# A change to a kernel

A Trainium2 kernel in Tile for eight cores. Each change is traced through the code before it is run; then its result is given, and at the end why.

## The inputs

From the reference program:

~~~python
D_MODEL = 1024
BATCH = 1
SEQ = 1024
DEPTH = 1
SB_HEADS = 16
SB_HEAD_DIM = 64
SB_WIDTH = SB_HEADS * SB_HEAD_DIM
SB_BLOCK = 128
GLA_HEADS = 4
GLA_KEY_WIDTH = D_MODEL // 2
GLA_VALUE_WIDTH = D_MODEL
GLA_DK = GLA_KEY_WIDTH // GLA_HEADS
GLA_DV = GLA_VALUE_WIDTH // GLA_HEADS
GLA_GATE_RANK = 16
GLA_GATE_TAU = 16.0
GLA_CHUNK = 64
D_FF = -(-8 * D_MODEL // (3 * 256)) * 256
RMS_EPS = 1e-6
IN_SIZES = (SB_WIDTH, SB_WIDTH, SB_WIDTH,
            GLA_KEY_WIDTH, GLA_KEY_WIDTH, GLA_VALUE_WIDTH, GLA_VALUE_WIDTH, GLA_GATE_RANK,
            D_MODEL, D_MODEL)
IN_WIDTH = sum(IN_SIZES)
kernel_name = "hybrid_stickbreak_gla_gated_block"
_drawn_inputs = setup_float32
def setup_float32(seed: int = 0) -> dict:
    key = jax.random.key(0)
    ks = jax.random.split(key, 16)
    f32 = jnp.float32
    nrm = lambda k, shape, fan_in: jax.random.normal(k, shape, f32) * (fan_in ** -0.5)
    gain = lambda k, shape: 1.0 + 0.02 * jax.random.normal(k, shape, f32)
    return {
        "x": jax.random.normal(ks[0], (BATCH, SEQ, D_MODEL), f32),
        "norm1_g": gain(ks[1], (DEPTH, D_MODEL)),
        "w_in": nrm(ks[2], (DEPTH, D_MODEL, IN_WIDTH), D_MODEL),
        "sb_q_norm_g": gain(ks[3], (DEPTH, SB_HEAD_DIM)),
        "sb_k_norm_g": gain(ks[4], (DEPTH, SB_HEAD_DIM)),
        "gla_gate_w2": nrm(ks[5], (DEPTH, GLA_GATE_RANK, GLA_KEY_WIDTH), GLA_GATE_RANK),
        "gla_gate_b": 0.1 * jax.random.normal(ks[6], (DEPTH, GLA_KEY_WIDTH), f32),
        "gla_out_norm_g": gain(ks[7], (DEPTH, GLA_DV)),
        "w_branch_sb": nrm(ks[8], (DEPTH, SB_WIDTH, D_MODEL), SB_WIDTH),
        "w_branch_gla": nrm(ks[9], (DEPTH, GLA_VALUE_WIDTH, D_MODEL), GLA_VALUE_WIDTH),
        "w_out": nrm(ks[10], (DEPTH, D_MODEL, D_MODEL), D_MODEL),
        "norm2_g": gain(ks[11], (DEPTH, D_MODEL)),
        "w_ffn_gate": nrm(ks[12], (DEPTH, D_MODEL, D_FF), D_MODEL),
        "w_ffn_up": nrm(ks[13], (DEPTH, D_MODEL, D_FF), D_MODEL),
        "w_ffn_down": nrm(ks[14], (DEPTH, D_FF, D_MODEL), D_FF),
    }
def setup_float32(seed=0):
    import zlib
    import numpy as np
    out = dict(_drawn_inputs(seed))
    spreads = {}
    factors = {'norm1_g': 3.243,
     'sb_q_norm_g': 22.578,
     'sb_k_norm_g': 29.11,
     'gla_gate_b': 3.792,
     'gla_out_norm_g': 8.0,
     'norm2_g': 11.349}
    for name, (base, spread) in spreads.items():
        noise = np.random.default_rng([zlib.crc32(name.encode()), seed]).standard_normal(out[name].shape)
        drawn = base * np.exp(spread * noise) if base else spread * noise
        out[name] = __import__('jax').numpy.asarray(drawn.astype(out[name].dtype))
    for name, factor in factors.items():
        out[name] = (out[name] * factor).astype(out[name].dtype)
    return out
def setup_inputs():
    return {k: jnp.asarray(v).astype(jnp.bfloat16) for k, v in setup_float32(0).items()}
~~~

## The kernel

This version passes the check below.

~~~python
from contextlib import ExitStack
import concourse.bass as bass
from concourse import mybir
F32 = mybir.dt.float32
BF = mybir.dt.bfloat16
FP = mybir.dt.float16
AF = mybir.ActivationFunctionType
ALU = mybir.AluOpType
AX = mybir.AxisListType
GROUPS = [list(range(8))]
EPS = 1e-6
SB0 = 14336
OT = SB0 + 4 * 4096 + 3 * 2080 + 4 * 2048
HT = OT + 2048
CW = HT + 16384
SL = [CW + 18688 + 16384 * j for j in range(3)]
def input_shard_spec():
    four = ("core_a", "core_b")
    return {"gla_gate_w2": (None, None, four), "gla_gate_b": (None, four)}
def kernel(tc, ins, outs):
    nc = tc.nc
    out = outs[0]
    x = ins["x"][0]
    w_in = ins["w_in"][0].rearrange("(ko p) n -> p ko n", p=128)
    w_bsb = ins["w_branch_sb"][0].rearrange("(ko p) n -> p ko n", p=128)
    w_bgla = ins["w_branch_gla"][0].rearrange("(ko p) n -> p ko n", p=128)
    w_out = ins["w_out"][0].rearrange("(ko p) n -> p ko n", p=128)
    w_gate = ins["w_ffn_gate"][0].rearrange("(ko p) n -> p ko n", p=128)
    w_up = ins["w_ffn_up"][0].rearrange("(ko p) n -> p ko n", p=128)
    w_down = ins["w_ffn_down"][0].rearrange("(ko p) n -> p ko n", p=128)
    es = ExitStack()
    with es:
        pers = es.enter_context(tc.sbuf_pool(name="pers", bufs=1))
        big = es.enter_context(tc.sbuf_pool(name="big", bufs=1))
        KB = 1024
        ps = es.enter_context(tc.psum_pool(name="ps", bufs=1))
        def mm_ps():
            return ps.tile([128, 512], F32, name="mm", tag="mm", bufs=3)
        def z_ps():
            return ps.tile([128, 512], F32, name="z", tag="z", bufs=2)
        def tr_ps(dt):
            return ps.tile([128, 8, 128], dt, name="tr", tag="tr", bufs=2)
        def o_ps():
            return ps.tile([128, 512], F32, name="ops", tag="ops", bufs=1)
        ph1 = ExitStack()
        p1 = ph1.enter_context(tc.sbuf_pool(name="p1", bufs=1))
        def after(inst, prev):
            tc.add_manual_dep(inst.ins, prev.ins.name,
                              mybir.DependencyInfo(mybir.DependencyClass.NoSync, mybir.DependencyReason.DATA),
                              reason="act tables")
        pe = [None]
        def pinned(inst):
            if pe[0] is not None:
                after(inst, pe[0])
            pe[0] = inst
            return inst
        def mm(*a, **k):
            return pinned(nc.tensor.matmul(*a, **k))
        def tr(*a):
            return pinned(nc.tensor.transpose(*a))
        pid_s = nc.sync.partition_id()
        pid_g = nc.gpsimd.partition_id()
        ident_f = pers.tile([128, 128], FP, name="ident_f")
        ident_b = pers.tile([128, 128], BF, name="ident_b")
        ident_w = pers.tile([128, 128], F32, name="ident_w")
        ones = pers.tile([128, 128], F32, name="ones")
        nc.vector.memset(ones[:], 1.0)
        for idt in (ident_f, ident_b, ident_w):
            nc.gpsimd.affine_select(out=idt[:], in_=ones[:], pattern=[[-1, 128]], compare_op=ALU.is_equal,
                                    fill=0.0, base=0, channel_multiplier=1)
        nhalf = pers.tile([128, 16], F32, name="nhalf")
        nc.vector.memset(nhalf[:], -0.5)
        epst = pers.tile([128, 1], F32, name="epst")
        nc.vector.memset(epst[:], EPS)
        onesb = pers.tile([128, 1], BF, name="onesb")
        nc.vector.memset(onesb[:], 1.0)
        bones = pers.tile([128, 128], BF, name="bones")
        nc.vector.memset(bones[:], 0.0)
        for h in range(2):
            nc.vector.memset(bones[64 * h:64 * h + 64, 64 * h:64 * h + 64], 1.0)
        dmask = pers.tile([128, 32], F32, name="dmask")
        for b in range(4):
            nc.gpsimd.affine_select(out=dmask[32 * b:32 * b + 32, :], in_=ones[32 * b:32 * b + 32, 0:32],
                                    pattern=[[1, 32]], compare_op=ALU.is_ge, fill=0.0, base=0,
                                    channel_multiplier=-1)
        xts = []
        def load_x(b):
            xt = big.tile([128, 1024], BF, name="xt%d" % b, offset=2 * (b % 4) * KB)
            nc.sync.dma_start(out=xt[:], in_=x[b * 128:(b + 1) * 128, :])
            xts.append(xt)
        w_row = big.tile([128, 8, 400], BF, name="w_row", offset=CW)
        w_t = [big.tile([128, 8, 128], BF, name="w_t%d" % j, offset=CW + 6400 + 2048 * j) for j in range(6)]
        def col(dst, off):
            nc.sync.dma_start(out=dst, in_=w_in[:, :, bass.ds(off, 128)])
        load_x(0)
        g1 = pers.tile([128, 8], BF, name="g1")
        nc.scalar.dma_start(out=g1[:], in_=ins["norm1_g"][0].rearrange("(ko p) -> p ko", p=128))
        hd = pid_s // 2
        w_sk, w_sq, w_gk, w_gq, w_gs, w_gg = w_t
        load_x(1)
        col(w_row[:, :, 0:128], pid_s * 128 + 4096)
        nc.sync.dma_start(out=w_row[:, :, 128:144], in_=w_in[:, :, 6144:6160])
        load_x(2)
        load_x(3)
        col(w_row[:, :, 144:272], pid_s * 128 + 5120)
        col(w_row[:, :, 272:400], pid_s * 128 + 2048)
        col(w_sk[:], pid_s * 128 + 1024)
        col(w_sq[:], pid_s * 128)
        w2 = pers.tile([16, 128], BF, name="w2")
        nc.sync.dma_start(out=w2[:], in_=ins["gla_gate_w2"][0])
        gb = pers.tile([128, 1], BF, name="gb")
        nc.sync.dma_start(out=gb[:], in_=ins["gla_gate_b"][0].rearrange("(p o) -> p o", o=1))
        gqk = pers.tile([128, 2], BF, name="gqk")
        for j, nm in enumerate(("sb_q_norm_g", "sb_k_norm_g")):
            for h in range(2):
                nc.sync.dma_start(out=gqk[64 * h:64 * h + 64, j:j + 1],
                                    in_=ins[nm][0].rearrange("(p o) -> p o", o=1))
        gout = pers.tile([128, 128], BF, name="gout")
        half = pid_s % 2
        nc.sync.dma_start(out=gout[:], in_=ins["gla_out_norm_g"][0][bass.ds(half * 128, 128)].unsqueeze(0)
                            .to_broadcast([128, 128]))
        rmask = p1.tile([128, 4, 128], BF, name="rmask")
        nc.gpsimd.memset(rmask[:], 1.0)
        nc.gpsimd.memset(rmask[:, :, 0:1], 0.0)
        S = [p1.tile([128, 4, 128], BF, name="S%d" % hf) for hf in range(2)]
        for t in S:
            nc.gpsimd.memset(t[:], 0.0)
        ngb = pers.tile([128, 1], F32, name="ngb")
        nc.vector.tensor_scalar(out=ngb[:], in0=gb[:], scalar1=-1.0, scalar2=None, op0=ALU.mult)
        gsc = pers.tile([128, 1], F32, name="gsc")
        nc.vector.tensor_tensor(out=gsc[:], in0=gqk[:, 0:1], in1=gqk[:, 1:2], op=ALU.mult)
        nc.vector.tensor_scalar(out=gsc[:], in0=gsc[:], scalar1=0.125, scalar2=None, op0=ALU.mult)
        def rsqrt_mean(dst, ssum, n, w):
            a = nc.vector.tensor_scalar(out=dst, in0=ssum, scalar1=1.0 / n, scalar2=EPS, op0=ALU.mult, op1=ALU.add)
            nc.gpsimd.tensor_tensor(out=dst, in0=dst, in1=nhalf[:, 0:w], op=ALU.pow)
            return a
        hT = [big.tile([128, 8, 512], FP, name="hT%d" % hf, offset=HT + 8192 * hf) for hf in range(2)]
        gvlr, rsv = {}, {}
        scaled = []
        def norm_t(b):
            junk = big.tile([128, 1024], BF, name="junk", offset=12 * KB)
            ss = p1.tile([128, 1], F32, name="ss", tag="ss", bufs=2)
            nc.scalar.activation(out=junk[:], in_=xts[b][:], func=AF.Square, accum_out=ss[:])
            rs = p1.tile([128, 1], F32, name="rs", tag="rs", bufs=2)
            a = rsqrt_mean(rs[:], ss[:], 1024, 1)
            if scaled:
                after(a, scaled[-1])
            xn = big.tile([128, 1024], FP, name="xn", offset=(8 + 2 * (b % 2)) * KB)
            scaled.append(nc.vector.tensor_scalar(out=xn[:], in0=xts[b][:], scalar1=rs[:], scalar2=None,
                                                  op0=ALU.mult))
            tp = tr_ps(FP)
            for ko in range(8):
                tr(tp[:, ko, :], xn[:, ko * 128:(ko + 1) * 128], ident_f[:])
            nc.vector.tensor_tensor(out=hT[b // 4][:, :, b % 4 * 128:b % 4 * 128 + 128], in0=tp[:],
                                    in1=g1[:].unsqueeze(2).to_broadcast([128, 8, 128]), op=ALU.mult)
        def rows_a(b):
            pp = mm_ps()
            for ko in range(8):
                mm(pp[:, 0:144], lhsT=hT[b // 4][:, ko, b % 4 * 128:b % 4 * 128 + 128], rhs=w_row[:, ko, 0:144],
                   start=ko == 0, stop=ko == 7)
            gvlr[b] = p1.tile([128, 144], BF, name="gvlr", tag="gvlr", bufs=8)
            nc.scalar.activation(out=gvlr[b][:], in_=pp[:, 0:144], func=AF.Copy)
        def rows_b(b):
            pp = mm_ps()
            for ko in range(8):
                mm(pp[:, 0:256], lhsT=hT[b // 4][:, ko, b % 4 * 128:b % 4 * 128 + 128], rhs=w_row[:, ko, 144:400],
                   start=ko == 0, stop=ko == 7)
            rsv[b] = p1.tile([128, 256], FP, name="rsv", tag="rsv", bufs=8)
            nc.scalar.activation(out=rsv[b][:], in_=pp[:, 0:256], func=AF.Copy)
        flat = lambda t: t[:].rearrange("p a b -> p (a b)")
        def blkview(t, blk):
            return flat(t).rearrange("p (n l) -> p n l", l=blk)
        def t_proj(w, hf):
            pp = mm_ps()
            for ko in range(8):
                mm(pp[:], lhsT=w[:, ko, :], rhs=hT[hf][:, ko, :], start=ko == 0, stop=ko == 7)
            return pp
        def gla_gates(hf):
            tp = tr_ps(BF)
            for b in range(4):
                tr(tp[0:16, b, :], gvlr[4 * hf + b][:, 128:144], ident_b[:])
            lrT = p1.tile([16, 4, 128], BF, name="lrT%d" % hf)
            nc.scalar.activation(out=lrT[:], in_=tp[0:16, 0:4, :], func=AF.Copy)
            return lrT
        def gla_cum(hf, lrT, prev):
            pp = mm_ps()
            mm(pp[:], lhsT=w2[:], rhs=lrT[:], start=True, stop=True)
            sp = dtile()
            a = nc.scalar.activation(out=flat(sp), in_=pp[:], func=AF.Softplus, scale=-1.0, bias=ngb[:])
            if prev is not None:
                after(a, prev)
            cs = p1.tile([128, 4, 128], F32, name="cs%d" % hf)
            nc.vector.tensor_tensor_scan(out=flat(cs), data0=flat(rmask), data1=flat(sp), initial=0.0,
                                         op0=ALU.mult, op1=ALU.add)
            return cs, a
        def dtile():
            return p1.tile([128, 4, 128], F32, name="d", tag="d", bufs=4)
        sqT = [p1.tile([128, 4, 128], FP, name="sqT%d" % hf) for hf in range(2)]
        skT = [p1.tile([128, 4, 128], FP, name="skT%d" % hf) for hf in range(2)]
        nrq = [p1.tile([128, 4, 2], F32, name="nrq%d" % hf) for hf in range(2)]
        kps, sqs, qss = {}, {}, {}
        def sb_proj(hf, j):
            pp = t_proj((w_sk, w_sq)[j], hf)
            sq = sqs[j] = p1.tile([128, 512], BF, name="sqk", tag="sqk", bufs=2)
            nc.scalar.activation(out=sq[:], in_=pp[:], func=AF.Square)
            if j == 1:
                nc.vector.tensor_copy(out=flat(sqT[hf]), in_=pp[:])
            else:
                kps[hf] = dtile()
                nc.vector.tensor_scalar(out=flat(kps[hf]), in0=pp[:], scalar1=gsc[:], scalar2=None, op0=ALU.mult)
        def sb_sums(hf, j):
            if j == 0:
                qss[hf] = o_ps()
            qs = qss[hf]
            for b in range(4):
                mm(qs[:, 8 * j + 2 * b:8 * j + 2 * b + 2], lhsT=sqs[j][:, b * 128:(b + 1) * 128],
                   rhs=bones[:, 0:128:64], start=True, stop=True)
            r = p1.tile([128, 4, 2], F32, name="rk", tag="rks", bufs=2) if j == 0 else nrq[hf]
            rv = r[:].rearrange("p a b -> p (a b)")
            rsqrt_mean(rv, qs[:, 8 * j:8 * j + 8], 64, 8)
            if j == 1:
                nc.gpsimd.tensor_scalar(out=rv, in0=rv, scalar1=-1.0, scalar2=None, op0=ALU.mult)
                return
            rk = p1.tile([128, 4, 2, 64], FP, name="rk%d" % hf)
            nc.gpsimd.tensor_copy(out=rk[:], in_=r[:].unsqueeze(3).to_broadcast([128, 4, 2, 64]))
            return rk
        def sb_keys(hf, rk, kp):
            bc = mm_ps()
            for b in range(4):
                mm(bc[:, b * 128:(b + 1) * 128], lhsT=rk[:, b].rearrange("p h d -> p (h d)"),
                   rhs=ident_f[:], start=True, stop=True)
            nc.vector.tensor_tensor(out=flat(skT[hf]), in0=flat(kp), in1=bc[:], op=ALU.mult)
        def gla_exps(hf, cs, prev):
            def diff(blk, pos, eng):
                d = dtile()
                v = blkview(cs, blk)
                eng.tensor_tensor(out=blkview(d, blk), in0=v,
                                  in1=v[:, :, pos:pos + 1].to_broadcast([128, 512 // blk, blk]), op=ALU.subtract)
                return d
            def expo(out_, in_, sc):
                a = nc.scalar.activation(out=out_, in_=in_, func=AF.Exp, scale=sc)
                after(a, prev)
                return a
            T = lambda nm: p1.tile([128, 4, 128], BF, name="%s%d" % (nm, hf))
            r = {}
            for blk, eng in ((128, nc.gpsimd), (64, nc.vector)):
                h = blk // 2
                d = diff(blk, h - 1, eng)
                e = T("kq%d_" % blk)
                expo(blkview(e, blk)[:, :, 0:h], blkview(d, blk)[:, :, 0:h], 1.0 / 16)
                expo(blkview(e, blk)[:, :, h:blk], blkview(d, blk)[:, :, h:blk], -1.0 / 16)
                r[blk] = e
            d = diff(32, 15, nc.vector)
            nc.vector.tensor_scalar(out=flat(d), in0=flat(d), scalar1=1280.0, scalar2=-1280.0, op0=ALU.min, op1=ALU.max)
            r["kD"], r["qD"], r["qi"], r["kl"] = T("kD"), T("qD"), T("qi"), T("kl")
            expo(r["kD"][:], d[:], 1.0 / 16)
            expo(r["qD"][:], d[:], -1.0 / 16)
            expo(r["qi"][:], cs[:], -1.0 / 16)
            d = diff(128, 127, nc.gpsimd)
            expo(r["kl"][:], d[:], 1.0 / 16)
            r["dec"] = p1.tile([128, 4, 1], F32, name="dec%d" % hf)
            return r, expo(r["dec"][:], cs[:, :, 127:128], -1.0 / 16)
        def gla_proj(hf, j):
            t = p1.tile([128, 4, 128], BF, name="gkq%d" % j, tag="gkq%d" % j, bufs=2)
            pp = t_proj((w_gk, w_gq)[j], hf)
            nc.scalar.activation(out=flat(t), in_=pp[:], func=AF.Copy, scale=(1.0, 128.0 ** -0.5)[j])
            return t
        def gla_prod(hf, r, kT, qT):
            for blk in (128, 64):
                h = blk // 2
                ev = blkview(r[blk], blk)
                for src, sl in ((kT, slice(0, h)), (qT, slice(h, blk))):
                    nc.vector.tensor_tensor(out=ev[:, :, sl], in0=ev[:, :, sl], in1=blkview(src, blk)[:, :, sl],
                                            op=ALU.mult)
            for e, src in (("kD", kT), ("qD", qT), ("qi", qT), ("kl", kT)):
                nc.vector.tensor_tensor(out=r[e][:], in0=r[e][:], in1=src[:], op=ALU.mult)
        osend = p1.tile([128, 8, 386], BF, name="osend")
        og = pers.tile([128, 8, 386], BF, name="og")
        oall = pers.tile([128, 8, 128], FP, name="oall")
        ss8 = pers.tile([128, 8], F32, name="ss8")
        st = {}
        state = [None]
        def gla_scores(hf, r):
            Sh = S[hf]
            kq64, kq32, kD, qD = r[128], r[64], r["kD"], r["qD"]
            s64 = mm_ps()
            for c in range(4):
                mm(s64[0:64, c * 64:(c + 1) * 64], lhsT=kq64[:, c, 0:64], rhs=kq64[:, c, 64:128],
                                 start=True, stop=True)
            nc.scalar.activation(out=Sh[0:64, :, 64:128], in_=s64[0:64, 0:256].rearrange("p (c i) -> p c i", c=4),
                                 func=AF.Copy)
            s32 = mm_ps()
            for c in range(4):
                for hh in range(2):
                    o0 = 64 * hh
                    mm(s32[o0:o0 + 32, c * 32:(c + 1) * 32], lhsT=kq32[:, c, o0:o0 + 32],
                                     rhs=kq32[:, c, o0 + 32:o0 + 64], start=True, stop=True)
            for hh in range(2):
                o0 = 64 * hh
                nc.scalar.activation(out=Sh[o0:o0 + 32, :, o0 + 32:o0 + 64],
                                     in_=s32[o0:o0 + 32, 0:128].rearrange("p (c i) -> p c i", c=4), func=AF.Copy)
            sD = mm_ps()
            for c in range(4):
                for b in range(4):
                    mm(sD[32 * b:32 * b + 32, c * 32:(c + 1) * 32], lhsT=kD[:, c, 32 * b:32 * b + 32],
                                     rhs=qD[:, c, 32 * b:32 * b + 32], start=True, stop=True,
                                     tile_position=(0, 32 * b))
            for b in range(4):
                sl = slice(32 * b, 32 * b + 32)
                nc.vector.tensor_tensor(out=Sh[sl, :, sl], in0=sD[sl, 0:128].rearrange("p (c i) -> p c i", c=4),
                                        in1=dmask[sl].unsqueeze(1).to_broadcast([32, 4, 32]), op=ALU.mult)
        def gla_state(hf, r):
            tp = tr_ps(BF)
            for c in range(4):
                tr(tp[:, c, :], r["kl"][:, c, :], ident_b[:])
            klr = p1.tile([128, 4, 128], BF, name="klr", tag="klr", bufs=2)
            nc.scalar.activation(out=klr[:], in_=tp[:, 0:4, :], func=AF.Copy)
            return klr
        def gla_update(hf, r, klr):
            up = mm_ps()
            for c in range(4 if hf == 0 else 3):
                mm(up[:, c * 128:(c + 1) * 128], lhsT=klr[:, c, :], rhs=gvlr[4 * hf + c][:, 0:128],
                                 start=True, stop=True)
            us = p1.tile([128, 4, 128], F32, name="us", tag="us", bufs=1)
            nu = 4 if hf == 0 else 3
            nc.scalar.activation(out=us[:, 0:nu, :], in_=up[:].rearrange("p (c i) -> p c i", c=4)[:, 0:nu, :], func=AF.Copy)
            for c in range(nu):
                sb = p1.tile([128, 128], BF, name="stb", tag="stb", bufs=7)
                if state[0] is None:
                    cur = us[:, c, :]
                else:
                    t = p1.tile([128, 128], F32, name="state", tag="state", bufs=2)
                    nc.gpsimd.tensor_scalar(out=t[:], in0=state[0], scalar1=r["dec"][:, c, :], scalar2=None, op0=ALU.mult)
                    nc.gpsimd.tensor_tensor(out=t[:], in0=t[:], in1=us[:, c, :], op=ALU.add)
                    cur = t[:]
                nc.gpsimd.tensor_copy(out=sb[:], in_=cur)
                st[4 * hf + c] = sb
                state[0] = cur
        def gla_silu(hf, prev):
            sr = p1.tile([128, 4, 128], BF, name="sr", tag="sr", bufs=2)
            for b in range(4):
                rr = rsv[4 * hf + b][:, 0:128]
                a = nc.scalar.activation(out=sr[:, b, :], in_=rr, func=AF.Sigmoid)
                after(a, prev)
                nc.gpsimd.tensor_tensor(out=sr[:, b, :], in0=sr[:, b, :], in1=rr, op=ALU.mult)
            nc.gpsimd.tensor_tensor(out=sr[:], in0=sr[:], in1=gout[:].unsqueeze(1).to_broadcast([128, 4, 128]),
                                    op=ALU.mult)
            return sr, a
        def gla_out(hf, r, sr):
            op = mm_ps()
            for c4 in range(4):
                c = 4 * hf + c4
                dst = op[:, c4 * 128:(c4 + 1) * 128]
                mm(dst, lhsT=S[hf][:, c4, :], rhs=gvlr[c][:, 0:128], start=True, stop=c == 0)
                if c > 0:
                    mm(dst, lhsT=r["qi"][:, c4, :], rhs=st[c - 1][:], start=False, stop=True)
            cl = slice(4 * hf, 4 * hf + 4)
            osq = p1.tile([128, 4, 128], BF, name="osq", tag="sqk", bufs=2)
            opv = op[:].rearrange("p (c i) -> p c i", c=4)
            nc.scalar.activation(out=osq[:], in_=opv, func=AF.Square)
            ob = p1.tile([128, 4, 128], BF, name="ob", tag="ob", bufs=1)
            nc.scalar.activation(out=ob[:], in_=opv, func=AF.Copy)
            nc.gpsimd.tensor_tensor(out=osend[:, cl, 0:128], in0=ob[:], in1=sr[:], op=ALU.mult)
            nc.vector.tensor_reduce(out=ss8[:, cl], in_=osq[:], axis=AX.X, op=ALU.add)
            nc.vector.tensor_copy(out=osend[:, cl, 128], in_=ss8[:, cl])
            nc.vector.tensor_tensor(out=osend[:, cl, 129], in0=ss8[:, cl], in1=osend[:, cl, 128], op=ALU.subtract)
        def gates(j, hf, prev):
            pp = t_proj((w_gg, w_gs)[j], hf)
            a = nc.scalar.activation(out=osend[:, 4 * hf:4 * hf + 4, 130 + 128 * j:258 + 128 * j],
                                     in_=pp[:].rearrange("p (c i) -> p c i", c=4), func=AF.Sigmoid)
            after(a, prev)
            return a
        oT = big.tile([128, 8, 128], FP, name="oT", offset=OT)
        cnt = 0
        ws, wTs = {}, {}
        PO = SB0 + 4 * 4096
        TO = PO + 3 * 2080
        nbs = {}
        def sb_z(i, c, prev):
            nonlocal cnt
            W = 128 * (i + 1)
            if c == 0:
                nbs[i] = [(big.tile([128, 1024], F32, name="nb", offset=SB0 + 4096 * ((cnt + h) % 4)), cnt + h)
                          for h in range(2)]
                cnt += 2
            c0 = 512 * c
            wc = min(512, W - c0)
            zs = [z_ps(), z_ps()]
            for h in range(2):
                hp = slice(64 * h, 64 * h + 64)
                mm(zs[h][:, 0:wc], lhsT=sqT[i // 4][hp, i % 4, :], rhs=skT[c][hp, 0:wc // 128, :],
                   start=True, stop=True)
            for h in range(2):
                a = nc.scalar.activation(out=nbs[i][h][0][:, c0:c0 + wc], in_=zs[h][:, 0:wc], func=AF.Sigmoid,
                                         scale=nrq[i // 4][:, i % 4, h:h + 1])
                after(a, prev)
            if c0 + wc < W:
                return a
            for h in range(2):
                nb, n = nbs[i][h]
                nc.gpsimd.affine_select(out=nb[:, W - 128:W], in_=nb[:, W - 128:W], pattern=[[-1, 128]],
                                        compare_op=ALU.is_gt, fill=1.0, base=0, channel_multiplier=1)
                P = big.tile([128, 1025], FP, name="P", offset=PO + 2080 * (n % 3))
                nc.vector.memset(P[:, W:W + 1], 1.0)
                rev = nb[:, 0:W][:, ::-1]
                nc.vector.tensor_tensor_scan(out=P[:, 0:W][:, ::-1], data0=rev, data1=rev, initial=1.0,
                                             op0=ALU.mult, op1=ALU.min)
                w = big.tile([128, 1024], FP, name="w", offset=2048 * (n % 4))
                nc.vector.tensor_tensor(out=w[:, 0:W], in0=P[:, 1:W + 1], in1=P[:, 0:W], op=ALU.subtract)
                ws[i, h] = (w, n)
            return a
        def sb_b(i):
            for h in range(2):
                w, n = ws[i, h]
                tp = tr_ps(FP)
                for j in range(i + 1):
                    tr(tp[:, j, :], w[:, j * 128:(j + 1) * 128], ident_f[:])
                wT = wTs[i, h] = big.tile([128, 8, 128], FP, name="wT", offset=TO + 2048 * (n % 4))
                nc.scalar.activation(out=wT[:, 0:i + 1, :], in_=tp[:, 0:i + 1, :], func=AF.Copy)
        def sb_c(i):
            op = o_ps()
            for j in range(i + 1):
                for h in range(2):
                    mm(op[64 * h:64 * h + 64, 0:128], lhsT=rsv[j][:, 128 + 64 * h:192 + 64 * h],
                       rhs=wTs[i, h][:, j, :], start=j == 0, stop=j == i)
            nc.scalar.activation(out=oT[:, i, :], in_=op[:, 0:128], func=AF.Copy)
        norm_t(0)
        norm_t(1)
        rows_a(0)
        norm_t(2)
        rows_a(1)
        norm_t(3)
        rows_a(2)
        rows_a(3)
        rows_b(0)
        lr0 = gla_gates(0)
        rows_b(1)
        cs0, sp0 = gla_cum(0, lr0, None)
        rows_b(2)
        rows_b(3)
        load_x(4)
        load_x(5)
        col(w_gk[:], hd * 128 + 3584)
        col(w_gq[:], hd * 128 + 3072)
        load_x(6)
        load_x(7)
        col(w_gg[:], pid_s * 128 + 7184)
        col(w_gs[:], pid_s * 128 + 6160)
        g2 = pers.tile([128, 8], BF, name="g2")
        nc.sync.dma_start(out=g2[:], in_=ins["norm2_g"][0].rearrange("(ko p) -> p ko", p=128))
        xo = pers.tile([128, 1024], BF, name="xo")
        nc.sync.dma_start(out=xo[:], in_=x[bass.ds(pid_s * 128, 128), :])
        sb_proj(0, 0)
        g0, e0 = gla_exps(0, cs0, sp0)
        sb_proj(0, 1)
        rk0 = sb_sums(0, 0)
        kT0 = gla_proj(0, 0)
        sb_sums(0, 1)
        qT0 = gla_proj(0, 1)
        gla_prod(0, g0, kT0, qT0)
        norm_t(4)
        norm_t(5)
        rows_a(4)
        sb_keys(0, rk0, kps[0])
        rows_b(4)
        norm_t(6)
        rows_a(5)
        gla_scores(0, g0)
        rows_b(5)
        sb_z(1, 0, e0)
        norm_t(7)
        rows_a(6)
        sb_z(3, 0, e0)
        klr0 = gla_state(0, g0)
        rows_b(6)
        sb_z(2, 0, e0)
        rows_a(7)
        sb_b(1)
        lr1 = gla_gates(1)
        sb_z(0, 0, e0)
        gla_update(0, g0, klr0)
        rows_b(7)
        sr0, early = gla_silu(0, e0)
        cs1, sp1 = gla_cum(1, lr1, early)
        sb_proj(1, 0)
        sb_b(3)
        rk1 = sb_sums(1, 0)
        sb_proj(1, 1)
        g1x, e1 = gla_exps(1, cs1, sp1)
        sb_b(2)
        kT1 = gla_proj(1, 0)
        sb_sums(1, 1)
        sb_c(1)
        sb_b(0)
        sb_keys(1, rk1, kps[1])
        sb_c(3)
        qT1 = gla_proj(1, 1)
        sb_z(7, 0, e1)
        sb_c(2)
        gla_out(0, g0, sr0)
        sb_z(7, 1, e1)
        gla_prod(1, g1x, kT1, qT1)
        sb_c(0)
        sr1, _ = gla_silu(1, e1)
        gates(0, 0, e1)
        sb_z(6, 0, e1)
        gla_scores(1, g1x)
        klr1 = gla_state(1, g1x)
        sb_z(6, 1, e1)
        gates(0, 1, e1)
        gla_update(1, g1x, klr1)
        sb_z(5, 0, e1)
        gates(1, 0, e1)
        sb_z(5, 1, e1)
        sb_b(7)
        gates(1, 1, e1)
        sb_c(7)
        gla_out(1, g1x, sr1)
        sb_z(4, 0, e1)
        sb_b(6)
        sb_z(4, 1, e1)
        sb_c(6)
        with tc.collective(replica_groups=GROUPS, shared_outs=[og[:], oall[:]], sems=2) as cc:
            inc = cc.remote_dma_broadcast_einops(og[:], osend[:], remote_sem=cc.sems[0], rearrange="R p S f -> S p R f")
            cc.wait_inc(cc.sems[0], inc, acquire=[og[:]])
            sb_b(5)
            sb_c(5)
            sb_b(4)
            sb_c(4)
            inc = cc.remote_dma_broadcast_einops(oall[:], oT[:], remote_sem=cc.sems[1], rearrange="R p S f -> S p R f")
            cc.wait_inc(cc.sems[1], inc, acquire=[oall[:]])
        ph1.close()
        p2 = es.enter_context(tc.sbuf_pool(name="p2", bufs=1, reuse_waits="tile"))
        def load(ap, off, nk=8, nn=1024):
            t = big.tile([128, 8192], BF, name="wr", offset=off)
            v = t[:].rearrange("p (k n) -> p k n", k=nk)
            nc.sync.dma_start(out=v, in_=ap)
            return v
        wbg = load(w_bgla, SL[0])
        wbs = load(w_bsb, SL[1])
        wo = load(w_out, SL[2])
        def t_mm(wv, rhs, n):
            pp = mm_ps()
            for q in range(4):
                c0 = n * 512 + q * 128
                for ko in range(8):
                    mm(pp[:, q * 128:(q + 1) * 128], lhsT=wv[:, ko, c0:c0 + 128], rhs=rhs[:, ko, :],
                                     start=ko == 0, stop=ko == 7)
            return pp, pp[:].rearrange("p (c i) -> p c i", c=4)
        sq4 = pers.tile([128, 4], F32, name="sq4")
        nc.vector.tensor_reduce(out=sq4[:], in_=og[:, :, 128:130].rearrange("p (h a) c -> p h a c", a=2),
                                axis=AX.XY, op=ALU.add)
        rg = pers.tile([128, 4], F32, name="rg")
        rsqrt_mean(rg[:], sq4[:], 256, 4)
        ogn = p2.tile([128, 8, 128], BF, name="ogn")
        for h in range(4):
            sl = slice(2 * h, 2 * h + 2)
            nc.vector.tensor_scalar(out=ogn[:, sl, :], in0=og[:, sl, 0:128], scalar1=rg[:, h:h + 1], scalar2=None,
                                    op0=ALU.mult)
        ogT = p2.tile([128, 8, 128], BF, name="ogT")
        tp = tr_ps(BF)
        for ko in range(8):
            tr(tp[:, ko, :], ogn[:, ko, :], ident_b[:])
        nc.vector.tensor_copy(out=ogT[:], in_=tp[:])
        t1 = p2.tile([128, 8, 128], BF, name="t1")
        for n in range(2):
            cl = slice(4 * n, 4 * n + 4)
            pp, pv = t_mm(wbg, ogT, n)
            nc.vector.tensor_tensor(out=t1[:, cl, :], in0=pv, in1=og[:, cl, 130:258], op=ALU.mult)
        mT = p2.tile([128, 8, 128], BF, name="mT")
        for n in range(2):
            pp, pv = t_mm(wbs, oall, n)
            for u in range(2):
                cl, pl = slice(4 * n + 2 * u, 4 * n + 2 * u + 2), slice(2 * u, 2 * u + 2)
                mt = p2.tile([128, 2, 128], F32, name="mt", tag="mt", bufs=2)
                nc.vector.tensor_tensor(out=mt[:], in0=pv[:, pl, :], in1=og[:, cl, 258:386], op=ALU.mult)
                nc.vector.tensor_tensor(out=mT[:, cl, :], in0=mt[:], in1=t1[:, cl, :], op=ALU.add)
        xT = p2.tile([128, 8, 128], BF, name="xT")
        tp = tr_ps(BF)
        for ko in range(8):
            tr(tp[:, ko, :], xo[:, ko * 128:(ko + 1) * 128], ident_b[:])
        nc.scalar.activation(out=xT[:], in_=tp[:], func=AF.Copy)
        x2g = p2.tile([128, 8, 128], BF, name="x2g")
        x2h = p2.tile([128, 8, 128], FP, name="x2h")
        x2q = p2.tile([128, 8, 128], BF, name="x2q")
        for n in range(2):
            pp, pv = t_mm(wo, mT, n)
            for u in range(2):
                cl, pl = slice(4 * n + 2 * u, 4 * n + 2 * u + 2), slice(2 * u, 2 * u + 2)
                x2 = p2.tile([128, 2, 128], F32, name="x2", tag="x2", bufs=3)
                nc.vector.tensor_tensor(out=x2[:], in0=pv[:, pl, :], in1=xT[:, cl, :], op=ALU.add)
                nc.vector.tensor_tensor(out=x2g[:, cl, :], in0=x2[:],
                                        in1=g2[:, cl].unsqueeze(2).to_broadcast([128, 2, 128]), op=ALU.mult)
                nc.scalar.activation(out=x2q[:, cl, :], in_=x2[:], func=AF.Square)
                nc.gpsimd.tensor_copy(out=x2h[:, cl, :], in_=x2[:])
        chunks = [(n * 512, 512) for n in range(5)] + [(2560, 256)]
        GU = [HT, CW, HT - 16384, HT - 32768, SL[0], HT]
        def row_rms():
            s2 = o_ps()
            for ko in range(8):
                mm(s2[:, 0:1], lhsT=x2q[:, ko, :], rhs=onesb[:], start=ko == 0, stop=ko == 7)
            rs2 = p2.tile([128, 1], F32, name="rs2")
            rsqrt_mean(rs2[:], s2[:, 0:1], 1024, 1)
            dg = p2.tile([128, 128], F32, name="dg")
            nc.vector.tensor_scalar(out=dg[:], in0=ident_w[:], scalar1=rs2[:], scalar2=None, op0=ALU.mult)
            return dg
        def spread(dg):
            R_ps = o_ps()
            mm(R_ps[:, 0:128], lhsT=ones[:], rhs=dg[:], start=True, stop=True)
            R = p2.tile([128, 128], F32, name="R")
            nc.vector.tensor_copy(out=R[:], in_=R_ps[:, 0:128])
            return R
        gate = []
        def load_gu(n):
            f0, fw = chunks[n]
            t = big.tile([128, 2, 8, fw], BF, name="gu%d" % n, offset=GU[n])
            for j, wsrc in enumerate((w_gate, w_up)):
                a = nc.sync.dma_start(out=t[:, j], in_=wsrc[:, :, f0:f0 + fw])
                if n == 2 and j == 0:
                    gate.append(a)
                elif n > 2:
                    after(a, gate[0])
            return t
        def load_d(n):
            if n == 0:
                t = p2.tile([128, 22, 256], BF, name="wd0")
            else:
                t = big.tile([128, 22, 256], BF, name="wd%d" % n, offset=[0, SL[1], SL[2], CW][n])
            after(nc.sync.dma_start(out=t[:], in_=w_down[:, :, n * 256:(n + 1) * 256]), gate[0])
            return t
        gus = [load_gu(n) for n in range(5)]
        wds = [load_d(n) for n in range(3)]
        aT = p2.tile([128, 22, 128], BF, name="aT")
        for n, (f0, fw) in enumerate(chunks):
            k = fw // 128
            gp, upp = mm_ps(), mm_ps()
            for j, pp in ((0, gp), (1, upp)):
                if n == 0 and j == 1:
                    dg = row_rms()
                for q in range(k):
                    for ko in range(8):
                        mm(pp[:, q * 128:(q + 1) * 128], lhsT=gus[n][:, j, ko, q * 128:(q + 1) * 128],
                                         rhs=x2g[:, ko, :], start=ko == 0, stop=ko == 7)
            if n == 0:
                R = spread(dg)
                gus.append(load_gu(5))
            if n == 1:
                wds.append(load_d(3))
            Rb = R[:].unsqueeze(1).to_broadcast([128, k, 128])
            gr = p2.tile([128, 4, 128], F32, name="gr", tag="gr", bufs=2)
            nc.vector.tensor_tensor(out=gr[:, 0:k], in0=gp[:, 0:fw].rearrange("p (c i) -> p c i", c=k), in1=Rb,
                                    op=ALU.mult)
            sl_ = p2.tile([128, 4, 128], F32, name="silu", tag="silu", bufs=2)
            nc.scalar.activation(out=sl_[:, 0:k], in_=gr[:, 0:k], func=AF.Silu)
            ur = p2.tile([128, 4, 128], F32, name="ur", tag="ur", bufs=2)
            nc.vector.tensor_tensor(out=ur[:, 0:k], in0=upp[:, 0:fw].rearrange("p (c i) -> p c i", c=k), in1=Rb,
                                    op=ALU.mult)
            nc.vector.tensor_tensor(out=aT[:, 4 * n:4 * n + k, :], in0=sl_[:, 0:k], in1=ur[:, 0:k], op=ALU.mult)
        fin = p2.tile([128, 1024], BF, name="fin")
        cols = [(0, 256), (256, 256), (512, 256), (768, 128), (896, 128)]
        rx = big.tile([128, 8, 1024], BF, name="rx", offset=HT - 32768)
        with tc.collective(replica_groups=GROUPS, shared_outs=[rx[:]], sems=len(cols)) as cc:
            for (c0, cw), sem in zip(cols, cc.sems):
                sl = slice(c0, c0 + cw)
                wv, w0 = wds[c0 // 256], c0 % 256
                yp = z_ps()
                for k2 in range(22):
                    mm(yp[:, 0:cw], lhsT=aT[:, k2, :], rhs=wv[:, k2, w0:w0 + cw], start=k2 == 0, stop=k2 == 21)
                    if k2 == 0:
                        for j in range(cw // 128):
                            mm(yp[:, j * 128:(j + 1) * 128], lhsT=x2h[:, c0 // 128 + j, :], rhs=ident_f[:],
                               start=False, stop=False)
                nc.vector.tensor_copy(out=fin[:, sl], in_=yp[:, 0:cw])
                dst = rx[:, :, sl]
                inc = cc.remote_dma_broadcast_einops(dst, fin[:, sl], remote_sem=sem, repeat="R p f -> S p R f")
                cc.wait_inc(sem, inc, acquire=[dst])
                if (c0 + cw) % 512 == 0:
                    h0 = c0 + cw - 512
                    nc.sync.dma_start(out=out[0, :, h0:h0 + 512].rearrange("(r p) f -> p r f", p=128),
                                      in_=rx[:, :, h0:h0 + 512])
~~~

## The check

Each version is built for the chip and then run in the instruction-level simulator with its race detector on. The run must end, and the outputs must be finite and agree with the reference within bounds. A version can fail by a data race, a semaphore race, a deadlock, NaN or inf, wrong values, a read of memory that it has not written, or a refusal by the build. The simulator fills memory that was never written with NaN and refuses most reads of bytes that still belong to an earlier tile. Tile gives a tile its slot at its first write; tiles of one tag take their slots in the order in which the code first writes them, while other ready work may be reordered; a deadlock over slots is found when the kernel is built.

## Change 1, to the kernel above

~~~diff
--- before.py
+++ after.py
@@ -273,7 +273,8 @@
                     nc.vector.tensor_tensor(out=ev[:, :, sl], in0=ev[:, :, sl], in1=blkview(src, blk)[:, :, sl],
                                             op=ALU.mult)
             for e, src in (("kD", kT), ("qD", qT), ("qi", qT), ("kl", kT)):
-                nc.vector.tensor_tensor(out=r[e][:], in0=r[e][:], in1=src[:], op=ALU.mult)
+                eng = nc.gpsimd if e == "qi" else nc.vector
+                eng.tensor_tensor(out=r[e][:], in0=r[e][:], in1=src[:], op=ALU.mult)
         osend = p1.tile([128, 8, 386], BF, name="osend")
         og = pers.tile([128, 8, 386], BF, name="og")
         oall = pers.tile([128, 8, 128], FP, name="oall")
@@ -355,15 +356,16 @@
                 if c > 0:
                     mm(dst, lhsT=r["qi"][:, c4, :], rhs=st[c - 1][:], start=False, stop=True)
             cl = slice(4 * hf, 4 * hf + 4)
-            osq = p1.tile([128, 4, 128], BF, name="osq", tag="sqk", bufs=2)
             opv = op[:].rearrange("p (c i) -> p c i", c=4)
-            nc.scalar.activation(out=osq[:], in_=opv, func=AF.Square)
+            for c4 in range(4):
+                osq = p1.tile([128, 128], BF, name="osq", tag="osq", bufs=2)
+                nc.scalar.activation(out=osq[:], in_=opv[:, c4, :], func=AF.Square,
+                                     accum_out=ss8[:, 4 * hf + c4:4 * hf + c4 + 1])
             ob = p1.tile([128, 4, 128], BF, name="ob", tag="ob", bufs=1)
             nc.scalar.activation(out=ob[:], in_=opv, func=AF.Copy)
             nc.gpsimd.tensor_tensor(out=osend[:, cl, 0:128], in0=ob[:], in1=sr[:], op=ALU.mult)
-            nc.vector.tensor_reduce(out=ss8[:, cl], in_=osq[:], axis=AX.X, op=ALU.add)
-            nc.vector.tensor_copy(out=osend[:, cl, 128], in_=ss8[:, cl])
-            nc.vector.tensor_tensor(out=osend[:, cl, 129], in0=ss8[:, cl], in1=osend[:, cl, 128], op=ALU.subtract)
+            nc.gpsimd.tensor_copy(out=osend[:, cl, 128], in_=ss8[:, cl])
+            nc.gpsimd.tensor_tensor(out=osend[:, cl, 129], in0=ss8[:, cl], in1=osend[:, cl, 128], op=ALU.subtract)
         def gates(j, hf, prev):
             pp = t_proj((w_gg, w_gs)[j], hf)
             a = nc.scalar.activation(out=osend[:, 4 * hf:4 * hf + 4, 130 + 128 * j:258 + 128 * j],
@@ -486,40 +488,40 @@
         sb_b(3)
         rk1 = sb_sums(1, 0)
         sb_proj(1, 1)
-        g1x, e1 = gla_exps(1, cs1, sp1)
+        sb_c(1)
+        sb_sums(1, 1)
         sb_b(2)
-        kT1 = gla_proj(1, 0)
-        sb_sums(1, 1)
-        sb_c(1)
-        sb_b(0)
+        gates(0, 0, sp1)
         sb_keys(1, rk1, kps[1])
         sb_c(3)
+        sb_z(7, 0, sp1)
+        sb_b(0)
+        sb_c(2)
+        sb_z(7, 1, sp1)
+        gates(0, 1, sp1)
+        sb_z(6, 0, sp1)
+        gates(1, 0, sp1)
+        gla_out(0, g0, sr0)
+        sb_z(6, 1, sp1)
+        sr1, _ = gla_silu(1, sp1)
+        sb_c(0)
+        mid = gates(1, 1, sp1)
+        g1x, e1 = gla_exps(1, cs1, mid)
+        kT1 = gla_proj(1, 0)
         qT1 = gla_proj(1, 1)
-        sb_z(7, 0, e1)
-        sb_c(2)
-        gla_out(0, g0, sr0)
-        sb_z(7, 1, e1)
+        sb_b(7)
         gla_prod(1, g1x, kT1, qT1)
-        sb_c(0)
-        sr1, _ = gla_silu(1, e1)
-        gates(0, 0, e1)
-        sb_z(6, 0, e1)
+        sb_z(5, 0, e1)
+        sb_c(7)
         gla_scores(1, g1x)
         klr1 = gla_state(1, g1x)
-        sb_z(6, 1, e1)
-        gates(0, 1, e1)
+        sb_z(5, 1, e1)
+        sb_b(6)
         gla_update(1, g1x, klr1)
-        sb_z(5, 0, e1)
-        gates(1, 0, e1)
-        sb_z(5, 1, e1)
-        sb_b(7)
-        gates(1, 1, e1)
-        sb_c(7)
+        sb_z(4, 0, e1)
+        sb_c(6)
+        sb_z(4, 1, e1)
         gla_out(1, g1x, sr1)
-        sb_z(4, 0, e1)
-        sb_b(6)
-        sb_z(4, 1, e1)
-        sb_c(6)
         with tc.collective(replica_groups=GROUPS, shared_outs=[og[:], oall[:]], sems=2) as cc:
             inc = cc.remote_dma_broadcast_einops(og[:], osend[:], remote_sem=cc.sems[0], rearrange="R p S f -> S p R f")
             cc.wait_inc(cc.sems[0], inc, acquire=[og[:]])
@@ -528,6 +530,7 @@
             sb_b(4)
             sb_c(4)
             inc = cc.remote_dma_broadcast_einops(oall[:], oT[:], remote_sem=cc.sems[1], rearrange="R p S f -> S p R f")
+            second = cc.last_trigger
             cc.wait_inc(cc.sems[1], inc, acquire=[oall[:]])
         ph1.close()
         p2 = es.enter_context(tc.sbuf_pool(name="p2", bufs=1, reuse_waits="tile"))
@@ -618,6 +621,9 @@
                 a = nc.sync.dma_start(out=t[:, j], in_=wsrc[:, :, f0:f0 + fw])
                 if n == 2 and j == 0:
                     gate.append(a)
+                    tc.add_manual_dep(a.ins, second.ins.name,
+                                      mybir.DependencyInfo(mybir.DependencyClass.Sync, mybir.DependencyReason.DATA),
+                                      reason="the exchange goes first")
                 elif n > 2:
                     after(a, gate[0])
             return t
@@ -674,7 +680,4 @@
                 dst = rx[:, :, sl]
                 inc = cc.remote_dma_broadcast_einops(dst, fin[:, sl], remote_sem=sem, repeat="R p f -> S p R f")
                 cc.wait_inc(sem, inc, acquire=[dst])
-                if (c0 + cw) % 512 == 0:
-                    h0 = c0 + cw - 512
-                    nc.sync.dma_start(out=out[0, :, h0:h0 + 512].rearrange("(r p) f -> p r f", p=128),
-                                      in_=rx[:, :, h0:h0 + 512])
+                nc.sync.dma_start(out=out[0, :, sl].rearrange("(r p) f -> p r f", p=128), in_=dst)
~~~

### Trace

1. The hunks, in order.
   - `gla_prod`: the `qi` product moves to GpSimd (SBUF bf16 operands).
   - `gla_out`: one `[128, 512]` square in tag `sqk` becomes four `[128, 128]` squares in a new tag `osq` (bufs=2), with `accum_out` into columns of `ss8`. The reduce goes, and the writes of `osend` columns 128 and 129 move to GpSimd.
   - Main sequence: from `sb_proj(1, 1)` on, the calls of `sb_c`, `sb_sums`, `sb_b`, `gates`, `sb_z`, `gla_out`, `gla_silu`, `gla_exps` and `gla_proj` are reordered. This touches PSUM tags `mm`, `z`, `tr`, `ops` and the offset slots of `nb`, `P`, `w`, `wT`.
   - Collective: `second = cc.last_trigger`.
   - `load_gu`: a Sync dependency from `second` to the n=2 gate load.
   - Tail: the output DMA runs per entry of `cols` instead of per 512 columns.

2. `gla_prod`. Operands `r["qi"]` and `qT` are SBUF bf16 `[128, 4, 128]`. GpSimd may read and write SBUF; the PSUM ban does not apply. `qi` is written by `expo(r["qi"][:], cs[:], -1.0 / 16)` before the product, and Tile tracks it. No fault here.

3. `gla_out`. For hf=0, c4=0 the accumulator goes to `ss8[:, 0:1]`; for hf=1, c4=3 it goes to `ss8[:, 7:8]`. All eight columns are written before `osend[:, cl, 128]` reads its half. The GpSimd copy and subtract read only SBUF. Column 129 still holds `ss8` minus its bf16 rounding, as the later sum over `128:130` expects. The square reads `opv` in PSUM on ScalarE, which is allowed. Tag `osq` adds 512 bytes per partition. The Trainium skill gives ScalarE an accumulator output that sums along the free dim, so each column is a fresh 128-element sum. This closes.

4. Offset slots after the reordering. The `sb_z` order is 1, 3, 2, 0, 7, 6, 5, 4 as before, so n is 0,1 / 2,3 / 4,5 / 6,7 / 8,9 / 10,11 / 12,13 / 14,15. For `w` (n % 4): block 7 takes slots 0,1 after `sb_b(2)`, which precedes `sb_z(7, 0, sp1)`. Block 6 takes 2,3 after `sb_b(0)`, which precedes `sb_z(6, 0, sp1)`. Block 5 takes 0,1 after `sb_b(7)`; block 4 takes 2,3 after `sb_b(6)`. For `wT`: block 2 reuses the slots of block 1 after `sb_c(1)`, block 0 those of block 3 after `sb_c(3)`, block 7 those of block 2 after `sb_c(2)`, block 6 those of block 0 after `sb_c(0)`. Every previous reader comes earlier in the code, so these slots close.

5. Tag `d`, bufs=4. After `sp1` and `kps[1]`, the four `diff` tiles of `gla_exps(1, ...)` come later than `sb_keys(1, rk1, kps[1])`, which is the last reader of `kps[1]`. That ordering is looser than before.

6. Tag `ops`, bufs=1: `o_ps()` returns `ps.tile([128, 512], F32, name="ops", tag="ops", bufs=1)`. It is called by `sb_sums` only when j is 0 (`if j == 0: qss[hf] = o_ps()`), and by each `sb_c`. The j=1 call reuses the stored tile: `qs = qss[hf]`. Question: does any `sb_c` fall between `sb_sums(1, 0)` and `sb_sums(1, 1)`?

7. The new sequence is `rk1 = sb_sums(1, 0)`, `sb_proj(1, 1)`, `sb_c(1)`, `sb_sums(1, 1)`. So `sb_c(1)` does fall between. In the old order the calls between the two were `sb_proj(1, 1)`, `gla_exps`, `sb_b(2)` and `gla_proj(1, 0)`. None of those takes `ops`: they use `mm` and `tr` only, and `sb_c(1)` came after `sb_sums(1, 1)`. For hf=0 the calls between are `gla_proj(0, 0)`, again `mm` only.

8. Follow the slot. `sb_sums(1, 0)` writes `qs[:, 0:8]`, so `qss[1]` takes the only `ops` slot. `sb_c(1)` requests a second `ops` tile, whose first write is `mm(op[0:64, 0:128], ...)` with i=1, j=0, h=0. That write needs the slot free, hence the release of `qss[1]`. A release depends on all accessors of the tile, and these include the matmuls of `sb_sums(1, 1)` into `qs[:, 8:16]` and the read `rsqrt_mean(rv, qs[:, 8:16], 64, 8)`.

9. Could the scheduler run `sb_sums(1, 1)` first? Both go through `mm`, which calls `pinned`: `after(inst, pe[0])` chains every TensorE instruction to its predecessor in code order. The first matmul of `sb_sums(1, 1)` therefore has an edge from the last matmul of `sb_c(1)`, namely j=1, h=1. So `sb_c(1)` waits for the release of `qss[1]`, the release waits for `sb_sums(1, 1)`, and `sb_sums(1, 1)` waits for `sb_c(1)`. No second slot exists and no reordering can break the chain: it is a closed cycle.

10. The other `ops` users after that point are `sb_c(3)`, `sb_c(2)`, `sb_c(0)`, `sb_c(7)`, `sb_c(6)`. Each writes, copies out to `oT` and is finished with its tile, so they would be harmless.

11. The remaining hunks. The gates write `osend` columns 130 to 385 in each half; both j and both hf are still called, so all of `osend` is written before the broadcast. `mid` is the returned activation, and `gla_exps` orders its exponentials after it. What `cc.last_trigger` holds is not in the printed lines. The tail covers (0,256), (256,256), (512,256), (768,128), (896,128), which is all 1024 columns once, each sent after its own `wait_inc` acquires `dst`.

12. Weighing. The `ops` cycle is certain on every schedule and arises when slots are assigned, before anything runs. The unseen `last_trigger` is only an unknown and would not come ahead as a shown fault. The forecast is a slot deadlock, found while the kernel is built, between `sb_c(1)` and `sb_sums(1, 1)`.

Verdict before the run: it deadlocks (chance of passing: 3 in 100).

### Result

The version deadlocked.

~~~text
concourse.bass_interp.DeadlockException: Deadlock detected!
Tile P_1054 (needed by I-1055, InstMemset from kernel.py::406) is waiting for a slot of tag 'offset=34880 bytes=2080 bufs=1 align_bytes=32' of pool 'big' (bufs=1); all of that tag's slots are held by P_975.
Tile gu0_1708 (needed by I-1709, InstDMACopy from kernel.py::621) is waiting for a slot of tag 'offset=47200 bytes=16384 bufs=1 align_bytes=32' of pool 'big' (bufs=1); live tiles on the bytes of that tag's free slots: hT0_179, hT1_180.
Tile gu1_1711 (needed by I-1712, InstDMACopy from kernel.py::621) is waiting for a slot of tag 'offset=63584 bytes=16384 bufs=1 align_bytes=32' of pool 'big' (bufs=1); live tiles on the bytes of that tag's free slots: w_t2_136, w_t3_137, w_t4_138.
Tile ops_891 (needed by I-892, InstMatmult from kernel.py::58) is waiting for a slot of tag 'ops' (without tag= or offset=, a tile's tag is its name) of pool 'ps' (bufs=1); all of that tag's slots are held by ops_869.
Tile d_1103 (needed by I-1104, InstTensorTensor from kernel.py::237) is waiting for a slot of tag 'd' (without tag= or offset=, a tile's tag is its name) of pool 'p1' (bufs=4); all of that tag's slots are held by d_1083, d_1088, d_1093, d_853.
Tile P_1240 (needed by I-1241, InstMemset from kernel.py::406) is waiting for a slot of tag 'offset=30720 bytes=2080 bufs=1 align_bytes=32' of pool 'big' (bufs=1); all of that tag's slots are held by P_983.
Tile P_1248 (needed by I-1249, InstMemset from kernel.py::406) is waiting for a slot of tag 'offset=32800 bytes=2080 bufs=1 align_bytes=32' of pool 'big' (bufs=1); all of that tag's slots are held by P_1046.
If the tiles on a line above must be live at the same time, raise bufs= for their tag or give some of them another tag.
If tiles on the same bytes must be live at the same time, give one of them other bytes, for example with offset= or a larger ring window.
[cut]
~~~

## Trying a fix

Steps 6 to 9 found it: ops_891, first written by matmul I-892, is the tile of sb_c(1), and its holder ops_869 is qss[1]. The change put sb_c(1) ahead of sb_sums(1, 1). A repair can return the last ops_869 use before it. The message ends at [cut].

~~~diff
--- before.py
+++ after.py
@@ -489,6 +489,6 @@
         rk1 = sb_sums(1, 0)
         sb_proj(1, 1)
+        sb_sums(1, 1)
         sb_c(1)
-        sb_sums(1, 1)
         sb_b(2)
         gates(0, 0, sp1)
~~~

The second half of qss[1] is now written and read before sb_c(1) asks for the single ops slot. sb_c(1) still precedes sb_b(2), whose wT tiles reuse block 1's slots. The waits on P, d, gu0 and gu1 look like consequences of the stalled PE chain. The new tag osq brings 512 bytes, which a count of the tiles leaves room for. The main remaining risk is the Sync edge from last_trigger, whose behaviour no printed line shows. Chance of passing: 88 in 100.

The patched version passed the check.

The run confirms that the single swap removes the slot cycle and that no second fault that the check finds lay behind it; the patched version was not run on a chip. The swap gives up only the change's placing of `sb_c(1)` before `sb_sums(1, 1)`. Calling `o_ps()` for each `j` in `sb_sums` would be another place to mend, untried. The pass does not prove the other hunks one by one.

## Why change 1 failed

The rule that decides the case comes from the code and Tile's slot order: a tile held across calls keeps its slot until its last accessor, and with `bufs=1` no other tile of the tag may be first written ahead of an access of the held tile that a dependency puts after that write, as `pinned` does here for TensorE. Before the change, `sb_sums(1, 1)` stood ahead of `sb_c(1)`, so `qss[1]` was finished before the next request.

On a chip. The build stops while the instructions are being ordered, so no program exists and nothing reaches a chip.

The trace in hindsight. The forecast was right. Steps 6 to 9 decided it: the shared `qss[hf]`, the single `ops` slot and the `pinned` chain.

Step 4 is incomplete on offset slots: it recounts `w` and `wT` but says "these slots close" without `nb`, whose slots go by n % 4, or `P`, whose slots go by n % 3. The `P` waits in the message do not show a separate cycle, since the patched version passes with the order of the `sb_z` and `sb_b` calls unchanged.

Step 3 is false where it says "All eight columns are written before" the read: each call of `gla_out` writes the four columns of its own half and then reads those four, which is all that is needed.

Steps 6 and 10 list the users of `ops` incompletely: `row_rms` and `spread` also call `o_ps()`, and step 10 leaves out `sb_c(5)` and `sb_c(4)` as well. Each of these finishes with its tile before the next request, so the forecast does not change.

The pass settles the unseen `cc.last_trigger` for the simulator.

To carry over. When calls are reordered around a pool tag, look at each tile held across calls. If a new tile of the tag is first written between its first and last access while all slots are held, check whether a pinned engine order or another dependency keeps the held tiles' remaining accesses from going first. With `bufs=1` a single such tile is enough.
